# A change to a kernel

A Trainium2 kernel in Tile. Each change is traced through the code before it is run; then its result is given, and at the end why.

## The inputs

From the reference program:

~~~python
D_MODEL = 1024
BATCH = 1
SEQ = 512
DEPTH = 1
MEM_LEN = 256
MIX_WIDTH = D_MODEL
HGRN_WIDTH = MIX_WIDTH // 2
MLSTM_WIDTH = MIX_WIDTH - HGRN_WIDTH
HGRN_HEADS = 4
HGRN_HEAD_DIM = HGRN_WIDTH // HGRN_HEADS
MLSTM_HEADS = 4
MLSTM_HEAD_DIM = MLSTM_WIDTH // MLSTM_HEADS
CONV_WIDTH = 5
XATTN_HEADS = 4
XATTN_HEAD_DIM = D_MODEL // XATTN_HEADS
D_FF = 4 * D_MODEL
CHUNK = 64
NORM_EPS = 1e-6
MLSTM_FGATE_BIAS = 3.0
IN_SPLITS = (HGRN_WIDTH, HGRN_WIDTH, HGRN_WIDTH, HGRN_WIDTH, HGRN_WIDTH,
             MLSTM_WIDTH, MLSTM_WIDTH, MLSTM_WIDTH, MLSTM_WIDTH,
             MLSTM_HEADS, MLSTM_HEADS, MLSTM_HEADS, MLSTM_HEADS)
D_IN = 5 * HGRN_WIDTH + 4 * MLSTM_WIDTH + 4 * MLSTM_HEADS
kernel_name = "bidir_hgrn2_mlstm_hybrid_encoder"
_drawn_inputs = setup_inputs
def setup_inputs(seed: int = 0) -> dict:
    key = jax.random.key(seed)
    ks = jax.random.split(key, 20)
    def nrm(k, shape, scale):
        return jax.random.normal(k, shape, jnp.float32) * scale
    def gain(k, shape):
        return 1.0 + 0.05 * jax.random.normal(k, shape, jnp.float32)
    fgate_offset = jnp.concatenate([jnp.zeros((D_IN - 2 * MLSTM_HEADS,), jnp.float32),
                                    jnp.full((2 * MLSTM_HEADS,), MLSTM_FGATE_BIAS, jnp.float32)])
    return {
        "x": nrm(ks[0], (BATCH, SEQ, D_MODEL), 1.0),
        "mem": nrm(ks[1], (BATCH, MEM_LEN, D_MODEL), 1.0),
        "norm_mix": gain(ks[2], (DEPTH, D_MODEL)),
        "norm_xattn": gain(ks[3], (DEPTH, D_MODEL)),
        "norm_mem": gain(ks[4], (DEPTH, D_MODEL)),
        "norm_mlp": gain(ks[5], (DEPTH, D_MODEL)),
        "norm_final": gain(ks[6], (D_MODEL,)),
        "w_in": nrm(ks[7], (DEPTH, D_MODEL, D_IN), D_MODEL ** -0.5),
        "b_in": nrm(ks[8], (DEPTH, D_IN), 0.02) + fgate_offset,
        "hgrn_lb_logits": nrm(ks[9], (2, DEPTH, HGRN_WIDTH), 0.5),
        "hgrn_norm": gain(ks[10], (DEPTH, HGRN_WIDTH)),
        "mlstm_conv_w": nrm(ks[11], (DEPTH, CONV_WIDTH, 2 * MLSTM_WIDTH), CONV_WIDTH ** -0.5),
        "mlstm_conv_b": nrm(ks[12], (DEPTH, 2 * MLSTM_WIDTH), 0.02),
        "mlstm_norm": gain(ks[13], (DEPTH, MLSTM_WIDTH)),
        "w_out": nrm(ks[14], (DEPTH, MIX_WIDTH, D_MODEL), MIX_WIDTH ** -0.5),
        "w_xq": nrm(ks[15], (DEPTH, D_MODEL, D_MODEL), D_MODEL ** -0.5),
        "w_xkv": nrm(ks[16], (DEPTH, D_MODEL, 2 * D_MODEL), D_MODEL ** -0.5),
        "w_xo": nrm(ks[17], (DEPTH, D_MODEL, D_MODEL), D_MODEL ** -0.5),
        "w_up": nrm(ks[18], (DEPTH, D_MODEL, D_FF), D_MODEL ** -0.5),
        "w_down": nrm(ks[19], (DEPTH, D_FF, D_MODEL), D_FF ** -0.5),
    }
def setup_inputs(seed=0):
    import zlib
    import numpy as np
    out = dict(_drawn_inputs(seed))
    spreads = {}
    factors = {'norm_xattn': 8.0,
     'norm_mem': 8.0,
     'hgrn_norm': 2.713,
     'mlstm_conv_b': 8.0,
     'mlstm_norm': 3.136,
     'norm_mlp': 6.197}
    for name, (base, spread) in spreads.items():
        noise = np.random.default_rng([zlib.crc32(name.encode()), seed]).standard_normal(out[name].shape)
        drawn = base * np.exp(spread * noise) if base else spread * noise
        out[name] = __import__('jax').numpy.asarray(drawn.astype(out[name].dtype))
    for name, factor in factors.items():
        out[name] = (out[name] * factor).astype(out[name].dtype)
    return out
~~~

## The kernel

This version passes the check below. Parts that the changes do not touch are left out, as marked.

~~~python
from contextlib import ExitStack
import numpy as np
import concourse.bass as bass
import concourse.tile as tile
from concourse import mybir
from concourse._compat import with_exitstack
F32 = mybir.dt.float32
F32R = mybir.dt.float32r
U8 = mybir.dt.uint8
AF = mybir.ActivationFunctionType
ALU = mybir.AluOpType
AX = mybir.AxisListType
PSUM = bass.MemoryType.PSUM
P = 128
S = 512
D = 1024
M = 256
KT = D // P
NT = S // P
NH = 4
EPS = 1e-6
NEG = -1.0e30
KSCALE = float(128 ** -0.5)
XSCALE = float(256 ** -0.5)
V_XATTN, V_MEM, V_MLP = 0, 8, 16
V_Q, V_FF, V_FB, V_G = 24, 28, 32, 36
V_MQK, V_MO, V_GATE = 40, 48, 52
V_HN, V_MN = 53, 57
V_CW, V_CB, V_LB = 61, 101, 109
NV = 117
C_ID, C_MF, C_MB, C_SEL, NC1 = 0, 128, 256, 384, 392
C_INC, C_SUF, C_ISUF, C_PRE, C_ONE = 0, 128, 256, 384, 512
NC_ = NC1 + 640
LEVELS = (1, 2, 4, 8, 16, 32, 64)
def _split_order():
    def d(m, c0, n):
        return [("d", m, 0, c0 + P * i) for i in range(n)]
    def t(m, k0, c0, n=4):
        return [("t", m, k0 + 2 * i, c0) for i in range(n)]
    seq = t("in", 0, 1536)
# ... lines 41 to 54 left out
SEQ = _split_order()
SIDX = {key: i for i, key in enumerate(SEQ)}
@with_exitstack
def trunk(ctx: ExitStack, tc: tile.TileContext, x, mem, wpk, wgate, vec, cst, lmask, rmask, rows, out):
    nc = tc.nc
    sb = ctx.enter_context(tc.tile_pool(name="sb", bufs=1))
    psm = ctx.enter_context(tc.tile_pool(name="psm", bufs=4, space=PSUM))
    pss = ctx.enter_context(tc.tile_pool(name="pss", bufs=4, space=PSUM))
    v, sc, gp, pe = nc.vector, nc.scalar, nc.gpsimd, nc.tensor
    cnt = [0]
    def nm(s):
        cnt[0] += 1
        return f"{s}_{cnt[0]}"
    def T(tag, w, bufs, dt=F32):
        return sb.tile([P, w], dt, tag=tag, name=nm(tag), bufs=bufs)
    def mmb():
        return psm.tile([P, 512], F32, tag="mm", name=nm("mm"))
    def smb():
        return pss.tile([P, 512], F32, tag="sm", name=nm("sm"))
    def tiny(w):
        return sb.tile([P, w], F32, tag=f"tiny{w}", name=nm("tiny"), bufs=2 if w == 8 else 6)
    def ap(t, off, *dims):
        a = t[:, :]
        return bass.AP(a.tensor, a.offset + off, [list(a.ap[0])] + [list(d) for d in dims])
    A16 = lambda: T("as", 2560, 2)
    A4 = lambda dt=F32: T("a4", 1024, 11, dt)
    T2 = lambda: T("t2", 516, 5)
    G4 = lambda dt=F32: T("gate", 1024, 2, dt)
    VV = lambda: T("vv", 516, 8)
    XT = lambda: [T("xT", 4096, 2, F32R) for _ in range(2)]
    YT1 = lambda: T("yT", 1024, 8, F32R)
    hl = lambda t: (t[:, 0:512], t[:, 512:1024])
    cs = sb.tile([P, NC1], F32, name="cs")
    vc = sb.tile([P, NV], F32, name="vc")
    lm = sb.tile([P, len(LEVELS) * P], U8, name="lm")
    ident = cs[:, C_ID:C_ID + P]
    gmix = G4()
    xin = [A16(), A16()]
    xtile = [xin[t // 2][:, (t % 2) * 1024:(t % 2) * 1024 + 1024] for t in range(4)]
    misc = sb.tile([P, 64], F32, name="misc")
    nh = misc[:, 0:1]
    nh0 = misc[:, 1:2]
    gp.memset(nh0, -0.5)
    sc.activation(nh, nh0, AF.Copy)
    def load_x(t):
        nc.sync.dma_start(out=xtile[t], in_=x[t * P:t * P + P, :])
    load_x(0)
    nc.scalar.dma_start(out=gmix, in_=rows[0:1, :].to_broadcast([P, D]))
    nc.scalar.dma_start(out=cs, in_=cst[:, 0:NC1])
    def small_setup():
        lmf = A4()
        nc.sync.dma_start(out=vc, in_=vec)
        nc.sync.dma_start(out=lmf[:, 0:len(LEVELS) * P], in_=lmask)
        v.tensor_copy(lm, lmf[:, 0:len(LEVELS) * P])
        v.tensor_copy(selr, cs[:, C_SEL:C_SEL + 8])
        le, lr = tiny(8), tiny(8)
        lg = vc[:, V_LB:V_LB + 8]
        v.tensor_tensor(out=le, in0=lg, in1=lg, op=ALU.subtract)
        sc.activation(le, le, AF.Exp)
        v.reciprocal(lr, le)
        v.tensor_tensor(out=le, in0=le, in1=lr, op=ALU.mult)
        v.tensor_tensor(out=lb[:, 0:8], in0=le, in1=le, op=ALU.subtract)
        v.tensor_scalar(out=lb[:, 8:16], in0=lb[:, 0:8], scalar1=-1.0, scalar2=1.0, op0=ALU.mult, op1=ALU.add)
        v.tensor_scalar(out=negb, in0=vc[:, V_FF:V_FF + 8], scalar1=-1.0, scalar2=None, op0=ALU.mult)
    selr = sb.tile([P, 8], F32R, name="selr")
    lb = misc[:, 10:26]
    negb = misc[:, 2:10]
    def rstd_of(ss, w, n):
        ms = tiny(w)
        v.tensor_scalar(out=ms, in0=ss, scalar1=1.0 / n, scalar2=EPS, op0=ALU.mult, op1=ALU.add)
        r = tiny(w)
        gp.tensor_tensor(out=r, in0=ms, in1=nh.to_broadcast([P, w]), op=ALU.pow)
        return r, ms
    st_tiles, hl_tiles = {}, {}
    def load(i):
        if i >= len(SEQ) or i in st_tiles:
            return
        t = T("st", 1024, 3)
        nc.sync.dma_start(out=t, in_=wpk[i])
        st_tiles[i] = t
    def split(i):
        if i >= len(SEQ) or i in hl_tiles:
            return
        load(i)
        s = st_tiles[i]
        hi, lo = T("wh", 1024, 3, F32R), T("wl", 1024, 3, F32R)
        split_out(hi, lo, s)
        hl_tiles[i] = (hi, lo)
    def weights(key):
        i = SIDX[key]
        with tc.high_priority():
            for n in range(i, i + 3):
                split(n)
            load(i + 3)
        return hl_tiles[i]
    def split_out(dst_hi, dst_lo, src):
        sc.activation(dst_hi, src, AF.Copy)
        v.tensor_tensor(out=dst_lo, in0=src, in1=dst_hi.bitcast(F32), op=ALU.subtract)
    def mm3(ps, ah, al, bh, bl, first, last):
        pe.matmul(ps, lhsT=ah, rhs=bh, start=first, stop=False)
        pe.matmul(ps, lhsT=ah, rhs=bl, start=False, stop=False)
        pe.matmul(ps, lhsT=al, rhs=bh, start=False, stop=last)
    def xk(tiles, n=512):
        o = []
        for k in range(8):
            t = tiles[k // 4]
            b = (k % 4) * 2 * n
            o.append((t[:, b:b + n], t[:, b + n:b + 2 * n]))
        return o
    def proj_d(mat, c0, xs, n=512, count=2):
        for j in range(count):
            wh, wl = weights(("d", mat, 0, c0 + P * j))
            ps = mmb()
            for k in range(8):
                z = slice(k * P, k * P + P)
                mm3(ps[:, :n], wh[:, z], wl[:, z], xs[k][0], xs[k][1], k == 0, k == 7)
            yield ps
    def proj_t(mat, k0, c0, xs, ntile=4, mid=None, late=False):
        acc = [mmb() for _ in range(ntile)]
        def part(t, q, w):
            for k in range(2):
                kk = 2 * q + k
                xh, xl = xs[kk][0][:, t * P:t * P + P], xs[kk][1][:, t * P:t * P + P]
                z = slice(k * 512, k * 512 + 512)
                mm3(acc[t], xh, xl, w[0][:, z], w[1][:, z], kk == 0, kk == 7)
        for q in range(2 if late else 3):
            if q == 2 and mid is not None:
                mid()
            w = weights(("t", mat, k0 + 2 * q, c0))
            for t in range(ntile):
                part(t, q, w)
        tail = [(q, weights(("t", mat, k0 + 2 * q, c0))) for q in range(2 if late else 3, 4)]
        for t in range(ntile):
            for q, w in tail:
                part(t, q, w)
            yield t, acc[t]
    xT = XT()
    load(0)
# ... lines 193 to 195 left out
    load_x(3)
    junk = G4()
    for t in range(4):
        xt = xtile[t]
        ss = tiny(1)
        sc.activation(junk, xt, AF.Square, accum_out=ss)
        r, _ = rstd_of(ss, 1, D)
        for g in range(2):
            xg = xt[:, g * 512:g * 512 + 512]
            v.scalar_tensor_tensor(out=xg, in0=xg, scalar=r, in1=gmix[:, g * 512:g * 512 + 512], op0=ALU.mult, op1=ALU.mult)
            ps = smb()
            for k in range(4):
                pe.transpose(ps[:, k * P:k * P + P], xg[:, k * P:k * P + P], ident)
            p3 = ps[:, :].rearrange("p (k t) -> p k t", t=P)
            hi = ap(xT[g], t * P, [1024, 4], [1, P])
            lo = ap(xT[g], 512 + t * P, [1024, 4], [1, P])
            split_out(hi, lo, p3)
        if t == 0:
            split(0)
    small_setup()
    xs = xk(xT)
    vh = []
    def bias_row(i):
        b = T2()
        nc.sync.dma_start(out=b[:, 0:512], in_=rows[1 + i // 2:2 + i // 2, (i % 2) * 512:(i % 2) * 512 + 512].to_broadcast([P, 512]))
        return b
    bvh = bias_row(0)
    for t, ps in proj_t("in", 0, 1536, xs):
        d = VV()
        v.tensor_tensor(out=d[:, 0:512], in0=ps, in1=bvh[:, 0:512], op=ALU.add)
        vh.append(d)
    ys = [hl(YT1()) for _ in range(8)]
    def hgrn_evac(p, which, psums, st):
        for j, ps in psums:
            h = 2 * p + j
            if which == 0:
                sg = T2()
                bq = vc[:, V_Q + h:V_Q + h + 1]
                sc.activation(sg[:, 0:512], ps, AF.Sigmoid, bias=bq)
                qt = T2()
                v.scalar_tensor_tensor(out=qt[:, 0:512], in0=ps, scalar=bq, in1=sg[:, 0:512], op0=ALU.add, op1=ALU.mult)
                st[h] = {"q": qt}
            else:
                dr = which - 1
                s_ = st[h]
                if dr == 0:
                    s_["f"], s_["k"] = A4(), A4()
                z = slice(dr * 512, dr * 512 + 512)
                c = dr * 4 + h
                sg = s_["f"][:, z]
                sc.activation(sg, ps, AF.Sigmoid, bias=vc[:, V_FF + c:V_FF + c + 1])
                kk = s_["k"][:, z]
                sc.activation(kk, ps, AF.Sigmoid, bias=negb[:, c:c + 1], scale=-1.0)
                oml, lbc = lb[:, 8 + c:9 + c], lb[:, c:c + 1]
                v.tensor_scalar(out=sg, in0=sg, scalar1=oml, scalar2=lbc, op0=ALU.mult, op1=ALU.add)
                v.tensor_scalar(out=kk, in0=kk, scalar1=oml, scalar2=None, op0=ALU.mult)
    def hgrn_chain(h, s_):
        q, f, k = s_["q"], s_["f"], s_["k"]
        q2 = A4()
        v.tensor_tensor(out=q2[:, 0:512], in0=q[:, 0:512], in1=f[:, 512:1024], op=ALU.mult)
        v.tensor_tensor(out=q2[:, 512:1024], in0=q[:, 0:512], in1=f[:, 0:512], op=ALU.mult)
        A = A16()
        Adiag = ap(A, 0, [512 + P, 4], [1, P])
        kc = T2()
        v.tensor_tensor(out=kc[:, 0:512], in0=k[:, 0:512], in1=k[:, 512:1024], op=ALU.add)
        ps = smb()
        for w in range(4):
            z = slice(w * P, w * P + P)
            pe.matmul(ps[:, z], lhsT=kc[:, z], rhs=q[:, z], start=True, stop=True)
        sc.activation(Adiag, ps[:, :].rearrange("p (w t) -> p w t", t=P), AF.Copy)
        yield
        for li, L in enumerate(LEVELS):
            nb = 512 // (2 * L)
            kc = T2()
            sc.activation(kc[:, 0:512].rearrange("p (b e j) -> p b e j", e=2, j=L),
                          ap(k, 0, [2 * L, nb], [512 + L, 2], [1, L]), AF.Copy)
            ps = smb()
            for w in range(4):
                z = slice(w * P, w * P + P)
                pe.matmul(ps[:, z], lhsT=kc[:, z],
                          rhs=ap(q2, w * P, [2 * L, P // (2 * L)], [512 + L, 2], [1, L]), start=True, stop=True)
            v.copy_predicated(Adiag, lm[:, li * P:li * P + P].unsqueeze(1).to_broadcast([P, 4, P]),
                              ps[:, :].rearrange("p (w t) -> p w t", t=P))
            update(q2, k, f, L)
            yield
        ps = smb()
        for b in range(2):
            w0, w1 = slice(b * 256, b * 256 + P), slice(b * 256 + P, b * 256 + 256)
            pe.matmul(ps[:, b * 256 + P:b * 256 + 256], lhsT=k[:, w0], rhs=q2[:, 512 + b * 256 + P:512 + b * 256 + 256], start=True, stop=True)
            pe.matmul(ps[:, b * 256:b * 256 + P], lhsT=k[:, 512 + b * 256 + P:512 + b * 256 + 256], rhs=q2[:, w0], start=True, stop=True)
        sc.activation(ap(A, P, [1024 + 256, 2], [1, P]), ap(ps, P, [256, 2], [1, P]), AF.Copy)
        sc.activation(ap(A, 512, [1024 + 256, 2], [1, P]), ap(ps, 0, [256, 2], [1, P]), AF.Copy)
        update(q2, k, f, 128)
        yield
        for dr in range(2):
            ps = smb()
            for i in range(2):
                if dr == 0:
                    pe.matmul(ps[:, i * 256:i * 256 + 256], lhsT=k[:, i * P:i * P + P], rhs=q2[:, 768:1024], start=True, stop=True)
                else:
                    pe.matmul(ps[:, i * 256:i * 256 + 256], lhsT=k[:, 768 + i * P:768 + i * P + P], rhs=q2[:, 0:256], start=True, stop=True)
            dst = ap(A, 256, [512, 2], [1, 256]) if dr == 0 else ap(A, 1024, [512, 2], [1, 256])
            sc.activation(dst, ps[:, :].rearrange("p (i t) -> p i t", t=256), AF.Copy)
        yield
        ps = smb()
        for t in range(4):
            for s in range(4):
                pe.matmul(ps[:, t * P:t * P + P], lhsT=A[:, s * 512 + t * P:s * 512 + t * P + P],
                          rhs=vh[s][:, h * P:h * P + P], start=(s == 0), stop=(s == 3))
        o = T2()
        sc.activation(o[:, 0:512], ps, AF.Copy)
        yield
        yield from head_out(o, s_["gate"], V_HN + h, h)
    def update(q2, k, f, L):
        nb = 512 // (2 * L)
# ... lines 311 to 326 left out
    def head_out(o, gate, gcol, idx):
        junk = T2()
        ss = tiny(4)
        for t in range(4):
            z = slice(t * P, t * P + P)
            sc.activation(junk[:, z], o[:, z], AF.Square, accum_out=ss[:, t:t + 1])
        r, _ = rstd_of(ss, 4, P)
        v.tensor_tensor(out=o[:, 0:512].rearrange("p (t e) -> p t e", e=P),
                        in0=o[:, 0:512].rearrange("p (t e) -> p t e", e=P),
                        in1=r.unsqueeze(2).to_broadcast([P, 4, P]), op=ALU.mult)
        ps = smb()
        for t in range(4):
            z = slice(t * P, t * P + P)
            pe.transpose(ps[:, z], o[:, z], ident)
        v.scalar_tensor_tensor(out=gate, in0=ps, scalar=vc[:, gcol:gcol + 1], in1=gate, op0=ALU.mult, op1=ALU.mult)
        split_out(ys[idx][0], ys[idx][1], gate)
        yield
    ml = {}
    def gates_proj():
        gst = T("st", 1024, 3)
        nc.sync.dma_start(out=gst[:, 0:1024], in_=wgate)
        gh, gl = T("wh", 1024, 3, F32R), T("wl", 1024, 3, F32R)
        split_out(gh, gl, gst)
        ps = mmb()
        for k in range(8):
            z = slice(k * P, k * P + P)
            mm3(ps, gh[:, z], gl[:, z], xs[k][0], xs[k][1], k == 0, k == 7)
        grow = A4()
        sc.activation(grow[:, 0:512], ps, AF.Identity, bias=vc[:, V_GATE:V_GATE + 1])
        ml["grow"] = grow
    def gates_chain():
        grow = ml["grow"]
        ps = smb()
        for t in range(4):
            pe.transpose(ps[:, t * P:t * P + P], grow[:, t * P:t * P + P], ident)
        gt = sb.tile([P, 64], F32, name="gt")
        v.tensor_copy(gt[:, :].rearrange("p (w g h) -> p w g h", g=4, h=4), ap(ps, 0, [P, 4], [32, 4], [1, 4]))
        ig = ap(gt, 0, [16, 4], [1, 8])
        z = ap(gt, 8, [16, 4], [1, 8])
        w3 = lambda t: t[:, :].rearrange("p (w c) -> p w c", c=8)
        az, u, s, s2, pl = tiny(32), tiny(32), tiny(32), tiny(32), tiny(32)
        v.scalar_tensor_tensor(out=w3(az), in0=z, scalar=-1.0, in1=z, op0=ALU.mult, op1=ALU.min)
        sc.activation(u, az, AF.Exp)
# ... lines 370 to 386 left out
        bd = sb.tile([P, 128], F32, name="bd")
# ... lines 388 to 407 left out
        ps = smb()
# ... lines 409 to 413 left out
        nc.sync.dma_start(out=rm[0:64, 0:512], in_=rmask)
        yield
        fm = A4()
        Fr, mr = fm[:, 0:512], fm[:, 512:1024]
        gp.memset(Fr[0:64, 0:512], 0.0)
        gp.memset(mr[0:64, 0:512], 0.0)
        def rows_ap(t, dr):
            a = t[0:4, 0:512] if dr == 0 else t[32:36, 0:512]
            if dr == 0:
                return a
            return bass.AP(a.tensor, a.offset + 511, [list(a.ap[0]), [-1, 512]])
        for dr in range(2):
            v.tensor_tensor_scan(out=rows_ap(mr, dr), data0=rows_ap(lrow, dr), data1=rows_ap(grow, dr),
                                 initial=0.0, op0=ALU.add, op1=ALU.max)
            v.tensor_tensor_scan(out=rows_ap(Fr, dr), data0=rows_ap(rm, dr), data1=rows_ap(lrow, dr),
                                 initial=0.0, op0=ALU.mult, op1=ALU.add)
        yield
        v.tensor_tensor(out=Fr[0:64, 0:512], in0=Fr[0:64, 0:512], in1=mr[0:64, 0:512], op=ALU.subtract)
        ar = sb.tile([64, 1024], F32R, name="ar")
        split_out(ar[:, 0:512], ar[:, 512:1024], Fr[0:64, 0:512])
        ml["ar"] = ar
        ps = smb()
        for t in range(4):
            pe.transpose(ps[:, t * 64:t * 64 + 64], mr[0:64, t * P:t * P + P], ident[0:64, 0:64])
        em = sb.tile([P, 32], F32, name="em")
        sc.activation(em[:, :].rearrange("p (w g h) -> p w g h", g=2, h=4), ap(ps, 0, [64, 4], [32, 2], [1, 4]), AF.Exp, scale=-1.0)
        ml["em"] = em
        yield
    mv = []
    def mv_proj():
        b = bias_row(1)
        for t, ps in proj_t("in", 0, 3584, xs):
            d = VV()
            gp.memset(ap(d, P, [129, 4], [1, 1]), 1.0)
            v.tensor_tensor(out=ap(d, 0, [129, 4], [1, P]), in0=ps[:, :].rearrange("p (h e) -> p h e", e=P),
                            in1=b[:, 0:512].rearrange("p (h e) -> p h e", e=P), op=ALU.add)
            mv.append(d)
            yield
    mq = {}
    def conv_evac(h, isk, ps):
        c = (4 if isk else 0) + h
        pad = T2()
        gp.memset(pad[:, 0:2], 0.0)
        gp.memset(pad[:, 514:516], 0.0)
        sc.activation(pad[:, 2:514], ps, AF.Identity, bias=vc[:, V_MQK + c:V_MQK + c + 1])
        acc = T2()
        a = acc[:, 0:512]
        cw = lambda j: vc[:, V_CW + j * 8 + c:V_CW + j * 8 + c + 1]
        v.tensor_scalar(out=a, in0=pad[:, 0:512], scalar1=cw(0), scalar2=vc[:, V_CB + c:V_CB + c + 1], op0=ALU.mult, op1=ALU.add)
        for j in range(1, 5):
            v.scalar_tensor_tensor(out=a, in0=pad[:, j:j + 512], scalar=cw(j), in1=a, op0=ALU.mult, op1=ALU.add)
        sg = pad[:, 0:512]
        sc.activation(sg, a, AF.Sigmoid)
        if not isk:
            mq[h] = A4()
        v.scalar_tensor_tensor(out=mq[h][:, isk * 512:isk * 512 + 512], in0=a, scalar=KSCALE if isk else 1.0,
                               in1=sg, op0=ALU.mult, op1=ALU.mult)
    def mlstm_chain(h, gate):
        q, k = mq[h][:, 0:512], mq[h][:, 512:1024]
        St = A16()
        bcol, ar, em = ml["bd"], ml["ar"], ml["em"]
        for dr in range(2):
            pa = smb()
            lw = selr[0:64, dr * 4 + h:dr * 4 + h + 1].to_broadcast([64, P])
            pe.matmul(pa, lhsT=lw, rhs=ar[:, 0:512], start=True, stop=False)
            pe.matmul(pa, lhsT=lw, rhs=ar[:, 512:1024], start=False, stop=True)
            am = T2()
            cm = cs[:, C_MF + dr * P:C_MF + dr * P + P]
            v.tensor_tensor(out=am[:, 0:512].rearrange("p (w t) -> p w t", t=P), in0=pa[:, :].rearrange("p (w t) -> p w t", t=P),
                            in1=cm.unsqueeze(1).to_broadcast([P, 4, P]), op=ALU.add)
            for ws in range(4):
                for wt in (range(ws, 4) if dr == 0 else range(0, ws + 1)):
                    gap = abs(wt - ws)
                    col = ws * 640 + ((wt - ws) * P if dr == 0 else (4 - ws) * P + wt * P)
                    src = (am if gap == 0 else pa)[:, wt * P:wt * P + P]
                    sc.activation(St[:, col:col + P], src, AF.Exp, bias=bcol(gap, ws, dr, h))
            yield
        for ws in range(4):
            ps = smb()
            pe.matmul(ps, lhsT=k[:, ws * P:ws * P + P], rhs=q, start=True, stop=True)
            nf = 512 - ws * P
            a = St[:, ws * 640:ws * 640 + nf]
            v.tensor_tensor(out=a, in0=a, in1=ps[:, ws * P:512], op=ALU.mult)
            a = St[:, ws * 640 + nf:ws * 640 + 640]
            v.tensor_tensor(out=a, in0=a, in1=ps[:, 0:(ws + 1) * P], op=ALU.mult)
            if ws % 2 == 1:
                yield
        ho = T2()
        for wt in range(4):
            ps = smb()
            for dr in range(2):
                wss = list(range(0, wt + 1)) if dr == 0 else list(range(wt, 4))
                for i, ws in enumerate(wss):
                    col = ws * 640 + ((wt - ws) * P if dr == 0 else (4 - ws) * P + wt * P)
                    pe.matmul(ps[:, dr * 129:dr * 129 + 129], lhsT=St[:, col:col + P], rhs=mv[ws][:, h * 129:h * 129 + 129],
                              start=(i == 0), stop=(i == len(wss) - 1))
            den = ap(ps, P, [129, 2], [1, 1])
            e2 = ap(em, wt * 8 + h, [4, 2], [1, 1])
            nd = tiny(2)
            n3 = nd[:, :].unsqueeze(2)
            v.tensor_scalar(out=n3, in0=den, scalar1=-1.0, scalar2=None, op0=ALU.mult)
            v.tensor_tensor(out=n3, in0=n3, in1=den, op=ALU.max)
            v.tensor_tensor(out=n3, in0=n3, in1=e2, op=ALU.max)
            rd = tiny(2)
            v.reciprocal(rd, nd)
            z = slice(wt * P, wt * P + P)
            sc.activation(ho[:, z], ps[:, 0:P], AF.Copy, scale=rd[:, 0:1])
            v.scalar_tensor_tensor(out=ho[:, z], in0=ps[:, 129:257], scalar=rd[:, 1:2], in1=ho[:, z], op0=ALU.mult, op1=ALU.add)
            if wt % 2 == 1:
                yield
        yield from head_out(ho, gate, V_MN + h, 4 + h)
    chains = []
    def step(n=1):
        for _ in range(n):
            for g in list(chains):
                try:
                    next(g)
                except StopIteration:
                    chains.remove(g)
    def drain():
        while chains:
            step()
    hst = {}
    def hgrn_proj(p):
        for which, g in enumerate((0, 512, 1024)):
            for j, ps in enumerate(proj_d("in", g + 256 * p, xs)):
                hgrn_evac(p, which, [(j, ps)], hst)
                step()
    def gate_proj(c0, bcol, silu):
        gt = G4()
        for j, ps in enumerate(proj_d("in", c0, xs)):
            g = gt[:, j * 512:j * 512 + 512]
            b = vc[:, bcol + j:bcol + j + 1]
            sc.activation(g, ps, AF.Sigmoid, bias=b)
            if silu:
                v.scalar_tensor_tensor(out=g, in0=ps, scalar=b, in1=g, op0=ALU.add, op1=ALU.mult)
            step()
        return gt
    def qk_proj(p):
        for isk in range(2):
            for j, ps in enumerate(proj_d("in", 2560 + 512 * isk + 256 * p, xs)):
                conv_evac(2 * p + j, isk, ps)
                step()
    gates_proj()
    chains.append(gates_chain())
    hgrn_proj(0)
    drain()
    def hgrn_start(p):
        gt = gate_proj(2048 + 256 * p, V_G + 2 * p, True)
        for j in range(2):
            hst[2 * p + j]["gate"] = gt[:, j * 512:j * 512 + 512]
            chains.append(hgrn_chain(2 * p + j, hst[2 * p + j]))
    def mlstm_start(p, gt):
        for j in range(2):
            chains.append(mlstm_chain(2 * p + j, gt[:, j * 512:j * 512 + 512]))
    hgrn_start(0)
    hgrn_proj(1)
    drain()
    hgrn_start(1)
    qk_proj(0)
    for _ in mv_proj():
        step(1)
    mo0 = gate_proj(4096, V_MO, False)
    drain()
    memT = [A4(F32R) for _ in range(4)]
    ms = [(memT[k // 2][:, (k % 2) * 512:(k % 2) * 512 + 256], memT[k // 2][:, (k % 2) * 512 + 256:(k % 2) * 512 + 512])
          for k in range(8)]
    mt = [A4(), A4()]
    for t in range(2):
        a = mt[t]
        nc.sync.dma_start(out=a, in_=mem[t * P:t * P + P, :])
        s2_ = tiny(2)
        for c in range(2):
            jk = smb()
            sc.activation(jk, a[:, c * 512:c * 512 + 512], AF.Square, accum_out=s2_[:, c:c + 1])
        ss = tiny(1)
        v.tensor_tensor(out=ss, in0=s2_[:, 0:1], in1=s2_[:, 1:2], op=ALU.add)
        r, _ = rstd_of(ss, 1, D)
        v.tensor_scalar(out=a, in0=a, scalar1=r, scalar2=None, op0=ALU.mult)
    for k in range(8):
        ps = smb()
        for t in range(2):
            pe.transpose(ps[:, t * P:t * P + P], mt[t][:, k * P:k * P + P], ident)
        g = vc[:, V_MEM + k:V_MEM + k + 1]
        hi, lo = ms[k]
        sc.activation(hi, ps[:, 0:256], AF.Copy, scale=g)
        v.scalar_tensor_tensor(out=lo, in0=ps[:, 0:256], scalar=g, in1=hi.bitcast(F32), op0=ALU.mult, op1=ALU.subtract)
    mlstm_start(0, mo0)
    qk_proj(1)
    mo1 = gate_proj(4352, V_MO + 2, False)
    drain()
    mlstm_start(1, mo1)
    kT = [A4(F32R) for _ in range(4)]
    for i in range(4):
        for j, ps in enumerate(proj_d("kv", 256 * i, ms, 256)):
            split_out(kT[i][:, j * 512:j * 512 + 256], kT[i][:, j * 512 + 256:j * 512 + 512], ps[:, :256])
            step()
    drain()
    mvx = {}
    for c in range(2):
        for t, ps in proj_t("kv", 0, 1024 + 512 * c, ms, 2):
            d = A4(F32R)
            split_out(d[:, 0:512], d[:, 512:1024], ps)
            mvx[t, c] = d
    xr = {}
    for c in range(2):
        for t in range(4):
            xr[t, c] = VV()[:, 0:512]
            nc.sync.dma_start(out=xr[t, c], in_=x[t * P:t * P + P, c * 512:c * 512 + 512])
    def stats(ssum, t, c):
        junk = T2()
        sc.activation(junk[:, 0:512], xr[t, c], AF.Square, accum_out=ssum[:, 2 * t + c:2 * t + c + 1])
    def proj_res(mat, k0, src, tgt, st, mid=None):
        for c in range(2):
            for t, ps in proj_t(mat, k0, 512 * c, src, mid=mid if c == 0 else None):
                v.tensor_tensor(out=xr[t, c], in0=ps, in1=xr[t, c], op=ALU.add)
                stats(st, t, c)
                transp(tgt, t, c)
    def transp(tgt, t, c):
        dst, gcol = tgt
        ps = smb()
        for k in range(4):
            pe.transpose(ps[:, k * P:k * P + P], xr[t, c][:, k * P:k * P + P], ident)
        for k in range(4):
            g = vc[:, gcol + 4 * c + k:gcol + 4 * c + k + 1]
            hi = dst[c][:, k * 1024 + t * P:k * 1024 + t * P + P]
            lo = dst[c][:, k * 1024 + 512 + t * P:k * 1024 + 512 + t * P + P]
            sc.activation(hi, ps[:, k * P:k * P + P], AF.Copy, scale=g)
            v.scalar_tensor_tensor(out=lo, in0=ps[:, k * P:k * P + P], scalar=g, in1=hi.bitcast(F32), op0=ALU.mult, op1=ALU.subtract)
    def rstd_tok(st, n=1.0):
        s4 = tiny(4)
        v.tensor_tensor(out=s4[:, :].unsqueeze(2), in0=ap(st, 0, [2, 4], [1, 1]), in1=ap(st, 1, [2, 4], [1, 1]), op=ALU.add)
        ms_ = tiny(4)
        v.tensor_scalar(out=ms_, in0=s4, scalar1=1.0 / D, scalar2=EPS, op0=ALU.mult, op1=ALU.add)
        return ms_
    st1 = misc[:, 26:34]
    x2T = XT()
    proj_res("out", 0, ys, (x2T, V_XATTN), st1)
    x2 = xk(x2T)
    ms1 = rstd_tok(st1)
    esc = misc[:, 50:58]
    gp.tensor_tensor(out=esc[:, 0:4], in0=ms1, in1=nh.to_broadcast([P, 4]), op=ALU.pow)
    v.tensor_scalar(out=esc[:, 0:4], in0=esc[:, 0:4], scalar1=XSCALE, scalar2=None, op0=ALU.mult)
    v.tensor_scalar(out=esc[:, 4:8], in0=esc[:, 0:4], scalar1=-1.0, scalar2=None, op0=ALU.mult)
    os_ = [None] * 8
    qd = {}
    def xq_proj(h):
        qd[h] = []
        for ps in proj_d("xq", 256 * h, x2):
            d = YT1()
            split_out(d[:, 0:512], d[:, 512:1024], ps)
            qd[h].append(d)
    pT, pp = {}, {}
    def scores(h):
        pp[h] = [smb(), smb()]
        for t in range(4):
            ps = smb()
            for j in range(2):
                qh, ql = qd[h][j][:, t * P:t * P + P], qd[h][j][:, 512 + t * P:512 + t * P + P]
                kh, kl = kT[h][:, j * 512:j * 512 + 256], kT[h][:, j * 512 + 256:j * 512 + 512]
                mm3(ps[:, 0:256], qh, ql, kh, kl, j == 0, j == 1)
            mx = tiny(1)
            v.tensor_reduce(out=mx, in_=ps[:, 0:256], op=ALU.max, axis=AX.X)
            v.tensor_tensor(out=mx, in0=mx, in1=esc[:, 4 + t:5 + t], op=ALU.mult)
            pr = T2()
            sm = tiny(1)
            sc.activation(pr[:, 0:256], ps[:, 0:256], AF.Exp, bias=mx, scale=esc[:, t:t + 1], accum_out=sm)
            rs = tiny(1)
            v.reciprocal(rs, sm)
            v.tensor_scalar(out=pr[:, 0:256], in0=pr[:, 0:256], scalar1=rs, scalar2=None, op0=ALU.mult)
            for j in range(2):
                pe.transpose(pp[h][j][:, t * P:t * P + P], pr[:, j * P:j * P + P], ident)
        pT[h] = T("as", 2560, 2, F32R)
        for j in range(2):
            split_out(pT[h][:, j * 1024:j * 1024 + 512], pT[h][:, j * 1024 + 512:j * 1024 + 1024], pp[h][j])
    def pv(h, bank=mmb):
        for j in range(2):
            ps = bank()
            for kt in range(2):
                vt = mvx[kt, h // 2]
                e0 = (h % 2) * 256 + j * P
                mm3(ps, vt[:, e0:e0 + P], vt[:, 512 + e0:512 + e0 + P], pT[h][:, kt * 1024:kt * 1024 + 512],
                    pT[h][:, kt * 1024 + 512:kt * 1024 + 1024], kt == 0, kt == 1)
            d = YT1()
            split_out(d[:, 0:512], d[:, 512:1024], ps)
            os_[2 * h + j] = hl(d)
    xq_proj(0)
    for h in range(4):
        if h < 3:
            xq_proj(h + 1)
        scores(h)
        if h > 0:
            pv(h - 1)
    st2 = misc[:, 34:42]
    x3T = XT()
    proj_res("xo", 0, os_, (x3T, V_MLP), st2, lambda: pv(3, smb))
    x3 = xk(x3T)
    ms2 = rstd_tok(st2)
    r2 = misc[:, 58:62]
    v.reciprocal(r2, ms2)
    pending = []
    def finish(t, r):
        sc.activation(xr[t, 0], xr[t, 0], AF.Copy, scale=r)
        nc.sync.dma_start(out=out[t * P:t * P + P, 0:512], in_=xr[t, 0])
        z = xr[t, 1]
        v.scalar_tensor_tensor(out=z, in0=z, scalar=r, in1=gfin[:, 512:1024], op0=ALU.mult, op1=ALU.mult)
        nc.scalar.dma_start(out=out[t * P:t * P + P, 512:1024], in_=z)
    st3 = misc[:, 42:50]
    for f in range(4):
        if f % 2 == 0:
            act = [hl(YT1()) for _ in range(8)]
        else:
            act = [hl(A4(F32R)) for _ in range(8)]
        for i in range(4):
            for j, ps in enumerate(proj_d("up", 1024 * f + 256 * i, x3)):
                rl = T2()[:, 0:512]
                sc.activation(rl, ps, AF.Relu)
                v.tensor_tensor(out=rl, in0=rl, in1=rl, op=ALU.mult)
                split_out(act[2 * i + j][0], act[2 * i + j][1], rl)
        for c in range(2):
            fin = f == 3
            if fin and c == 0:
                gfin = G4()
                nc.sync.dma_start(out=gfin, in_=rows[3:4, :].to_broadcast([P, D]))
            for t, ps in proj_t("down", 8 * f, 512 * c, act, late=fin and c == 1):
                z = xr[t, c]
                v.scalar_tensor_tensor(out=z, in0=ps, scalar=r2[:, t:t + 1], in1=z, op0=ALU.mult, op1=ALU.add)
                if not fin:
                    continue
                stats(st3, t, c)
                if c == 0:
                    v.tensor_tensor(out=z, in0=z, in1=gfin[:, 0:512], op=ALU.mult)
                    continue
                s1 = tiny(1)
                v.tensor_tensor(out=s1, in0=st3[:, 2 * t:2 * t + 1], in1=st3[:, 2 * t + 1:2 * t + 2], op=ALU.add)
                r, _ = rstd_of(s1, 1, D)
                pending.append((t, r))
                if len(pending) > 1:
                    finish(*pending.pop(0))
    finish(*pending.pop(0))
def _consts():
    i = np.arange(P)
    tau, s = i[:, None], i[None, :]
    c = np.zeros((P, NC_), np.float32)
    c[:, C_ID:C_ID + P] = tau == s
    c[:, NC1 + C_INC:NC1 + C_INC + P] = tau <= s
    c[:, NC1 + C_SUF:NC1 + C_SUF + P] = tau > s
    c[:, NC1 + C_ISUF:NC1 + C_ISUF + P] = tau >= s
    c[:, NC1 + C_PRE:NC1 + C_PRE + P] = tau < s
    c[:, NC1 + C_ONE:NC1 + C_ONE + P] = 1.0
    c[:, C_MF:C_MF + P] = np.where(tau <= s, 0.0, NEG)
    c[:, C_MB:C_MB + P] = np.where(tau >= s, 0.0, NEG)
    for j in range(8):
        c[j if j < 4 else 28 + j, C_SEL + j] = 1.0
    lmask = np.zeros((P, len(LEVELS) * P), np.float32)
    for n, L in enumerate(LEVELS):
        lmask[:, n * P:n * P + P] = (tau // (2 * L) == s // (2 * L)) & (tau // L != s // L)
    rmask = np.ones((64, S), np.float32)
    rmask[:32, 0::P] = 0.0
    rmask[32:, P - 1::P] = 0.0
    return c, lmask, rmask
def kernel(**inputs):
    import concourse.bacc as _bacc
    from concourse.bass_utils import run_bass_kernel_spmd as _run
    g = {k: np.asarray(a) for k, a in inputs.items()}
    f32 = np.float32
    x, mem = g["x"][0], g["mem"][0]
    mats = {"in": g["w_in"][0], "kv": g["w_xkv"][0], "out": g["w_out"][0], "xq": g["w_xq"][0],
            "xo": g["w_xo"][0], "up": g["w_up"][0], "down": g["w_down"][0]}
    wpk = np.empty((len(SEQ), P, 1024), f32)
    for i, (kind, m, k0, c0) in enumerate(SEQ):
        W = mats[m]
# ... lines 786 to 797 left out
    def put(c, a):
        a = np.asarray(a).reshape(-1, P)
        vec[:, c:c + a.shape[0]] = a.T
# ... lines 801 to 817 left out
    rows = np.zeros((4, D), f32)
    rows[0] = g["norm_mix"][0]
    rows[1, 0:512] = b_in[1536:2048]
    rows[1, 512:1024] = b_in[3584:4096]
    rows[3] = g["norm_final"]
    nc = _bacc.Bacc("TRN2", target_bir_lowering=False, num_devices=1)
    arrays, args = {}, []
    for name, a in (("x", x), ("mem", mem), ("wpk", wpk), ("wgate", wgate), ("vec", vec), ("cst", cst),
# ... lines 826 to 828 left out
        args.append(nc.dram_tensor(f"in_{name}", a.shape, mybir.dt.from_np(a.dtype), kind="ExternalInput").ap())
    o = nc.dram_tensor("out_0", (S, D), F32, kind="ExternalOutput").ap()
# ... lines 831 to 835 left out
~~~

## The check

Each version is built for the chip and then run in the instruction-level simulator with its race detector on. The run must end, and the outputs must be finite and agree with the reference within bounds. A version can fail by a data race, a semaphore race, a deadlock, NaN or inf, wrong values, a read of memory that it has not written, or a refusal by the build. The simulator fills memory that was never written with NaN and refuses most reads of bytes that still belong to an earlier tile. Tile gives a tile its slot at its first write; tiles of one tag take their slots in the order in which the code first writes them, while other ready work may be reordered; a deadlock over slots is found when the kernel is built. The race detector takes semaphore waits and drains, with what follows from them, as order. Queue order serves between TensorE's matmuls and transposes, except in the row-tile case below; on another engine it does not order a compute instruction's write after an earlier compute instruction's read, whatever the distance. It also counts as data races, when nothing orders them, two engines on one PSUM bank and 32-partition quadrant, reads included; two matmuls from different row tiles of one tiling mode into one bank and quadrant; and two Pool instructions in which different Q7 cores both read or both write the same 16 partitions, the cores being counted from each operand's start partition. A wait on an engine's compute instruction covers its earlier compute instructions. Most reads of SBUF or PSUM bytes last written under another tensor's name are refused, padding included.

## Change 1, to the kernel above

~~~diff
--- before.py
+++ after.py
@@ -1,4 +1,5 @@
 from contextlib import ExitStack
+from itertools import chain
 import numpy as np
 import concourse.bass as bass
 import concourse.tile as tile
@@ -88,7 +89,7 @@
     vc = sb.tile([P, NV], F32, name="vc")
     lm = sb.tile([P, len(LEVELS) * P], U8, name="lm")
     ident = cs[:, C_ID:C_ID + P]
-    gmix = G4()
+    grow1 = G4()
     xin = [A16(), A16()]
     xtile = [xin[t // 2][:, (t % 2) * 1024:(t % 2) * 1024 + 1024] for t in range(4)]
     misc = sb.tile([P, 64], F32, name="misc")
@@ -99,14 +100,18 @@
     def load_x(t):
         nc.sync.dma_start(out=xtile[t], in_=x[t * P:t * P + P, :])
     load_x(0)
-    nc.scalar.dma_start(out=gmix, in_=rows[0:1, :].to_broadcast([P, D]))
+    nc.scalar.dma_start(out=grow1[0:1, :], in_=rows[0:1, :])
     nc.scalar.dma_start(out=cs, in_=cst[:, 0:NC1])
+    one1 = misc[0:1, 63:64]
+    gp.memset(one1, 1.0)
+    gmix = [mmb(), mmb()]
+    for g in range(2):
+        pe.matmul(gmix[g], lhsT=one1.to_broadcast([1, P]), rhs=grow1[0:1, g * 512:g * 512 + 512], start=True, stop=True)
     def small_setup():
         lmf = A4()
         nc.sync.dma_start(out=vc, in_=vec)
         nc.sync.dma_start(out=lmf[:, 0:len(LEVELS) * P], in_=lmask)
         v.tensor_copy(lm, lmf[:, 0:len(LEVELS) * P])
-        v.tensor_copy(selr, cs[:, C_SEL:C_SEL + 8])
         le, lr = tiny(8), tiny(8)
         lg = vc[:, V_LB:V_LB + 8]
         v.tensor_tensor(out=le, in0=lg, in1=lg, op=ALU.subtract)
@@ -115,6 +120,7 @@
         v.tensor_tensor(out=le, in0=le, in1=lr, op=ALU.mult)
         v.tensor_tensor(out=lb[:, 0:8], in0=le, in1=le, op=ALU.subtract)
         v.tensor_scalar(out=lb[:, 8:16], in0=lb[:, 0:8], scalar1=-1.0, scalar2=1.0, op0=ALU.mult, op1=ALU.add)
+        v.tensor_copy(selr, cs[:, C_SEL:C_SEL + 8])
         v.tensor_scalar(out=negb, in0=vc[:, V_FF:V_FF + 8], scalar1=-1.0, scalar2=None, op0=ALU.mult)
     selr = sb.tile([P, 8], F32R, name="selr")
     lb = misc[:, 10:26]
@@ -178,11 +184,13 @@
                 z = slice(k * 512, k * 512 + 512)
                 mm3(acc[t], xh, xl, w[0][:, z], w[1][:, z], kk == 0, kk == 7)
         for q in range(2 if late else 3):
-            if q == 2 and mid is not None:
-                mid()
+            if mid is not None:
+                mid(q)
             w = weights(("t", mat, k0 + 2 * q, c0))
             for t in range(ntile):
                 part(t, q, w)
+        if mid is not None:
+            mid(3)
         tail = [(q, weights(("t", mat, k0 + 2 * q, c0))) for q in range(2 if late else 3, 4)]
         for t in range(ntile):
             for q, w in tail:
@@ -202,7 +210,7 @@
         r, _ = rstd_of(ss, 1, D)
         for g in range(2):
             xg = xt[:, g * 512:g * 512 + 512]
-            v.scalar_tensor_tensor(out=xg, in0=xg, scalar=r, in1=gmix[:, g * 512:g * 512 + 512], op0=ALU.mult, op1=ALU.mult)
+            v.scalar_tensor_tensor(out=xg, in0=xg, scalar=r, in1=gmix[g], op0=ALU.mult, op1=ALU.mult)
             ps = smb()
             for k in range(4):
                 pe.transpose(ps[:, k * P:k * P + P], xg[:, k * P:k * P + P], ident)
@@ -334,6 +342,7 @@
         v.tensor_tensor(out=o[:, 0:512].rearrange("p (t e) -> p t e", e=P),
                         in0=o[:, 0:512].rearrange("p (t e) -> p t e", e=P),
                         in1=r.unsqueeze(2).to_broadcast([P, 4, P]), op=ALU.mult)
+        yield
         ps = smb()
         for t in range(4):
             z = slice(t * P, t * P + P)
@@ -442,13 +451,12 @@
     mv = []
     def mv_proj():
         b = bias_row(1)
-        for t, ps in proj_t("in", 0, 3584, xs):
+        for t, ps in proj_t("in", 0, 3584, xs, mid=lambda q: step()):
             d = VV()
             gp.memset(ap(d, P, [129, 4], [1, 1]), 1.0)
             v.tensor_tensor(out=ap(d, 0, [129, 4], [1, P]), in0=ps[:, :].rearrange("p (h e) -> p h e", e=P),
                             in1=b[:, 0:512].rearrange("p (h e) -> p h e", e=P), op=ALU.add)
             mv.append(d)
-            yield
     mq = {}
     def conv_evac(h, isk, ps):
         c = (4 if isk else 0) + h
@@ -525,7 +533,7 @@
     chains = []
     def step(n=1):
         for _ in range(n):
-            for g in list(chains):
+            for g in chains[:2]:
                 try:
                     next(g)
                 except StopIteration:
@@ -568,13 +576,13 @@
             chains.append(mlstm_chain(2 * p + j, gt[:, j * 512:j * 512 + 512]))
     hgrn_start(0)
     hgrn_proj(1)
-    drain()
     hgrn_start(1)
     qk_proj(0)
-    for _ in mv_proj():
-        step(1)
+    mv_proj()
     mo0 = gate_proj(4096, V_MO, False)
-    drain()
+    mlstm_start(0, mo0)
+    qk_proj(1)
+    mo1 = gate_proj(4352, V_MO + 2, False)
     memT = [A4(F32R) for _ in range(4)]
     ms = [(memT[k // 2][:, (k % 2) * 512:(k % 2) * 512 + 256], memT[k // 2][:, (k % 2) * 512 + 256:(k % 2) * 512 + 512])
           for k in range(8)]
@@ -598,23 +606,19 @@
         hi, lo = ms[k]
         sc.activation(hi, ps[:, 0:256], AF.Copy, scale=g)
         v.scalar_tensor_tensor(out=lo, in0=ps[:, 0:256], scalar=g, in1=hi.bitcast(F32), op0=ALU.mult, op1=ALU.subtract)
-    mlstm_start(0, mo0)
-    qk_proj(1)
-    mo1 = gate_proj(4352, V_MO + 2, False)
-    drain()
     mlstm_start(1, mo1)
     kT = [A4(F32R) for _ in range(4)]
     for i in range(4):
         for j, ps in enumerate(proj_d("kv", 256 * i, ms, 256)):
             split_out(kT[i][:, j * 512:j * 512 + 256], kT[i][:, j * 512 + 256:j * 512 + 512], ps[:, :256])
             step()
-    drain()
     mvx = {}
     for c in range(2):
-        for t, ps in proj_t("kv", 0, 1024 + 512 * c, ms, 2):
+        for t, ps in proj_t("kv", 0, 1024 + 512 * c, ms, 2, mid=lambda q: step()):
             d = A4(F32R)
             split_out(d[:, 0:512], d[:, 512:1024], ps)
             mvx[t, c] = d
+    drain()
     xr = {}
     for c in range(2):
         for t in range(4):
@@ -657,56 +661,66 @@
     v.tensor_scalar(out=esc[:, 4:8], in0=esc[:, 0:4], scalar1=-1.0, scalar2=None, op0=ALU.mult)
     os_ = [None] * 8
     qd = {}
-    def xq_proj(h):
+    def xattn_chain(h):
+        sp = [smb(), smb()]
+        for t in range(4):
+            ps = sp[t // 2][:, (t % 2) * 256:(t % 2) * 256 + 256]
+            for j in range(2):
+                qh, ql = qd[h][j][:, t * P:t * P + P], qd[h][j][:, 512 + t * P:512 + t * P + P]
+                kh, kl = kT[h][:, j * 512:j * 512 + 256], kT[h][:, j * 512 + 256:j * 512 + 512]
+                mm3(ps, qh, ql, kh, kl, j == 0, j == 1)
+        mx, sm, rs = tiny(4), tiny(4), tiny(4)
+        prs = []
+        for u in range(2):
+            v.tensor_reduce(out=mx[:, 2 * u:2 * u + 2], in_=sp[u][:, :].rearrange("p (t k) -> p t k", k=256), op=ALU.max, axis=AX.X)
+            v.tensor_tensor(out=mx[:, 2 * u:2 * u + 2], in0=mx[:, 2 * u:2 * u + 2], in1=esc[:, 4 + 2 * u:6 + 2 * u], op=ALU.mult)
+            pr = T2()
+            for i in range(2):
+                t = 2 * u + i
+                sc.activation(pr[:, i * 256:i * 256 + 256], sp[u][:, i * 256:i * 256 + 256], AF.Exp, bias=mx[:, t:t + 1],
+                              scale=esc[:, t:t + 1], accum_out=sm[:, t:t + 1])
+            v.reciprocal(rs[:, 2 * u:2 * u + 2], sm[:, 2 * u:2 * u + 2])
+            for i in range(2):
+                z = pr[:, i * 256:i * 256 + 256]
+                v.tensor_scalar(out=z, in0=z, scalar1=rs[:, 2 * u + i:2 * u + i + 1], scalar2=None, op0=ALU.mult)
+            prs.append(pr)
+        yield
+        pp = [smb(), smb()]
+        for t in range(4):
+            for j in range(2):
+                c = (t % 2) * 256 + j * P
+                pe.transpose(pp[j][:, t * P:t * P + P], prs[t // 2][:, c:c + P], ident)
+        pT = T("as", 2560, 2, F32R)
+        for j in range(2):
+            split_out(pT[:, j * 1024:j * 1024 + 512], pT[:, j * 1024 + 512:j * 1024 + 1024], pp[j])
+        yield
+        for j in range(2):
+            ps = mmb() if h < 2 else smb()
+            for kt in range(2):
+                vt = mvx[kt, h // 2]
+                e0 = (h % 2) * 256 + j * P
+                mm3(ps, vt[:, e0:e0 + P], vt[:, 512 + e0:512 + e0 + P], pT[:, kt * 1024:kt * 1024 + 512],
+                    pT[:, kt * 1024 + 512:kt * 1024 + 1024], kt == 0, kt == 1)
+            d = YT1()
+            split_out(d[:, 0:512], d[:, 512:1024], ps)
+            os_[2 * h + j] = hl(d)
+    for h in range(4):
         qd[h] = []
         for ps in proj_d("xq", 256 * h, x2):
             d = YT1()
             split_out(d[:, 0:512], d[:, 512:1024], ps)
             qd[h].append(d)
-    pT, pp = {}, {}
-    def scores(h):
-        pp[h] = [smb(), smb()]
-        for t in range(4):
-            ps = smb()
-            for j in range(2):
-                qh, ql = qd[h][j][:, t * P:t * P + P], qd[h][j][:, 512 + t * P:512 + t * P + P]
-                kh, kl = kT[h][:, j * 512:j * 512 + 256], kT[h][:, j * 512 + 256:j * 512 + 512]
-                mm3(ps[:, 0:256], qh, ql, kh, kl, j == 0, j == 1)
-            mx = tiny(1)
-            v.tensor_reduce(out=mx, in_=ps[:, 0:256], op=ALU.max, axis=AX.X)
-            v.tensor_tensor(out=mx, in0=mx, in1=esc[:, 4 + t:5 + t], op=ALU.mult)
-            pr = T2()
-            sm = tiny(1)
-            sc.activation(pr[:, 0:256], ps[:, 0:256], AF.Exp, bias=mx, scale=esc[:, t:t + 1], accum_out=sm)
-            rs = tiny(1)
-            v.reciprocal(rs, sm)
-            v.tensor_scalar(out=pr[:, 0:256], in0=pr[:, 0:256], scalar1=rs, scalar2=None, op0=ALU.mult)
-            for j in range(2):
-                pe.transpose(pp[h][j][:, t * P:t * P + P], pr[:, j * P:j * P + P], ident)
-        pT[h] = T("as", 2560, 2, F32R)
-        for j in range(2):
-            split_out(pT[h][:, j * 1024:j * 1024 + 512], pT[h][:, j * 1024 + 512:j * 1024 + 1024], pp[h][j])
-    def pv(h, bank=mmb):
-        for j in range(2):
-            ps = bank()
-            for kt in range(2):
-                vt = mvx[kt, h // 2]
-                e0 = (h % 2) * 256 + j * P
-                mm3(ps, vt[:, e0:e0 + P], vt[:, 512 + e0:512 + e0 + P], pT[h][:, kt * 1024:kt * 1024 + 512],
-                    pT[h][:, kt * 1024 + 512:kt * 1024 + 1024], kt == 0, kt == 1)
-            d = YT1()
-            split_out(d[:, 0:512], d[:, 512:1024], ps)
-            os_[2 * h + j] = hl(d)
-    xq_proj(0)
-    for h in range(4):
-        if h < 3:
-            xq_proj(h + 1)
-        scores(h)
-        if h > 0:
-            pv(h - 1)
+            step()
+        chains.append(xattn_chain(h))
+        step()
+    def xo_mid(q):
+        if q == 3:
+            drain()
+        else:
+            step()
     st2 = misc[:, 34:42]
     x3T = XT()
-    proj_res("xo", 0, os_, (x3T, V_MLP), st2, lambda: pv(3, smb))
+    proj_res("xo", 0, os_, (x3T, V_MLP), st2, xo_mid)
     x3 = xk(x3T)
     ms2 = rstd_tok(st2)
     r2 = misc[:, 58:62]
@@ -735,7 +749,12 @@
             if fin and c == 0:
                 gfin = G4()
                 nc.sync.dma_start(out=gfin, in_=rows[3:4, :].to_broadcast([P, D]))
-            for t, ps in proj_t("down", 8 * f, 512 * c, act, late=fin and c == 1):
+            guard = ExitStack()
+            gen = proj_t("down", 8 * f, 512 * c, act, late=fin and c == 1)
+            first = next(gen)
+            if fin and c == 1:
+                guard.enter_context(tc.manual_schedule(engines={mybir.EngineType.DVE, mybir.EngineType.Activation}))
+            for t, ps in chain([first], gen):
                 z = xr[t, c]
                 v.scalar_tensor_tensor(out=z, in0=ps, scalar=r2[:, t:t + 1], in1=z, op0=ALU.mult, op1=ALU.add)
                 if not fin:
@@ -750,7 +769,9 @@
                 pending.append((t, r))
                 if len(pending) > 1:
                     finish(*pending.pop(0))
-    finish(*pending.pop(0))
+                if t == 3:
+                    finish(*pending.pop(0))
+            guard.close()
 def _consts():
     i = np.arange(P)
     tau, s = i[:, None], i[None, :]
~~~

### Trace

1. The diff in order.
   - `chain` is imported.
   - `gmix` becomes two "mm" banks, filled by matmuls from a one-row `grow1` (tag "gate") and `one1` (`misc` column 63).
   - The `selr` copy moves down inside `small_setup`.
   - `proj_t` calls `mid(q)` every trip and `mid(3)` before the tail.
   - The norm reads `gmix[g]` from PSUM.
   - `head_out` gains a `yield` between the normalisation and the transposes.
   - `mv_proj` steps chains through `mid` and is a plain function.
   - `step` advances only `chains[:2]`.
   - The drain before `hgrn_start(1)` and several later drains go, and `mlstm_start(0)`, `qk_proj(1)` and `mo1` move ahead of the memory block.
   - Cross-attention becomes `xattn_chain` (tags "sm", "t2", "as", "yT", "tiny4").
   - The last down projection runs under `tc.manual_schedule`, with `finish` moved into the loop.

2. The gain broadcast. `grow1[0:1, :]` is DMA-written on partition 0 and only that row is read. `one1 = misc[0:1, 63:64]` is memset by `gp` first; the other `misc` columns in use end at 61. The matmul has K=1, M=128, N=512: one 2 KiB bank of fp32, both operands fp32 starting at partition 0. The norm then has `in0` in SBUF and one tensor input in PSUM, which the Trainium skill's PSUM page allows for VectorE. A product with 1.0 keeps the gain. `gmix` holds two of four "mm" banks until the t=3 norm. `proj_t` then wants four, and their release depends on no "mm" tile, so this closes.

3. The `selr` move. `cs` is loaded before, and the first reader is `mlstm_chain`, far later. Closed.

4. Which chains are live when `hgrn_start(1)` runs? The drain after `hgrn_proj(0)` remains, so `gates_chain` is finished there. `hgrn_start(0)` appends h0 and h1 after its own `gate_proj`, so `chains = [h0, h1]` with no calls made.
   `hgrn_proj(1)` steps once per evacuation: 3 × 2 = 6 calls for each.
   `hgrn_start(1)` now follows without a drain: `gate_proj` steps twice, making 8 calls, then h2 and h3 are appended. `chains[:2]` is still h0, h1, so h2 and h3 do not start.

5. What each call of `hgrn_chain` does. Call 1 is the diagonal, ending at the first `yield`. Calls 2 to 8 are the seven `LEVELS`. Call 9 is the 128 blocks with `update(q2, k, f, 128)`. Call 10 is the `for dr` loop. Call 11 writes `o = T2()`. Call 12 enters `head_out`: `junk = T2()`, squares, `rstd_of`, the scaling of `o`, and the new `yield`. Call 13 transposes `o`, its last read. Call 14 ends the chain.

6. "a4" slots (11) at that point. With h0 and h1 past call 8, `f`, `k`, `q2` for each make 6, and `f`, `k` for h2 and h3 make 4, total 10. `mq[0]` makes 11, which fits. After call 9 the two `f` tiles have no further printed use; `mq[1]` then fits. The body of `update` is left out, so any temporary of its own is not counted. The "gate" tag has `gt` of pair 0 and of pair 1: 2 of 2. "as" has A of h0 and h1: 2 of 2.

7. "t2" slots (`T("t2", 516, 5)`) through `qk_proj(0)`. The question is whether five suffice with h2 and h3 waiting.
   - `hgrn_proj(1)` wrote `qt = T2()` for h2 and h3, stored as `st[h] = {"q": qt}`. Their last read is call 1 of h2 and h3, `rhs=q[:, z]`. Neither has started: 2 live.
   - isk=0, j=0: `pad`, `acc` bring 4 live, both free at the end; step is call 9 of h0 and h1.
   - isk=0, j=1: 4 again; step is call 10.
   - isk=1, j=0: 4 again; step is call 11. h0 writes its `o`, h1 writes its `o`: 4 live, q(h2), q(h3), o(h0), o(h1).
   - isk=1, j=1: `conv_evac(1, 1, ps)` writes `pad` with `gp.memset(pad[:, 0:2], 0.0)`: 5 live. Then `acc = T2()` is first written by `v.tensor_scalar(out=a, in0=pad[:, 0:512], ...)`: a sixth.

8. Can any of the five be released before that write through reordering of ready work? Each holder is tested.
   - `pad` is read by the `scalar_tensor_tensor` taps and reused as `sg`, all dependent on `acc`.
   - o(h0) and o(h1) are released only after the transposes in call 13. Those read `o` scaled by `r`, which comes from `ss`, which the Square activations produce while writing `junk = T2()` of call 12. That `junk` is a "t2" tile first written after `acc` in the code, so it cannot take a slot before `acc`.
   - q(h2) and q(h3) are released by the diagonal matmul with `lhsT=kc[:, z]`, where `kc = T2()` in call 1 of h2 and h3 is again later than `acc` in the tag.
   
   So all five holders wait on a "t2" tile ordered at or behind `acc`, and `acc` waits on one of them. This cycle does not depend on timing.

9. A check on whether the step count could be off by one. If call 11 fell one step later, `acc` would fit, so the count matters. `LEVELS = (1, 2, 4, 8, 16, 32, 64)` has seven entries; each loop trip yields once; one yield precedes them; the block section, the dr section and the `o` section yield once each: 1+7+1+1+1 = 11. Steps before the last `conv_evac`: 6 from `hgrn_proj(1)`, 2 from `gate_proj`, 3 from `qk_proj(0)`: 11. The two counts meet. In the earlier code the drain emptied h0 and h1 first, and h2 and h3 consumed their `q` at their first call in `qk_proj(0)`, so this pile-up did not exist.

10. Remaining places, briefly. `xattn_chain` writes all four slices of `mx`, `sm`, and `rs` before reading, and accumulates with `start` on columns of a shared bank: each pair's group finishes before the next begins, so bits cleared by the second `first_mm` harm nothing. `esc[:, 4 + 2 * u:6 + 2 * u]` stays inside 8 columns. At the tail, `finish` runs at t=1, 2, 3 and once more at t=3, covering t=0 to 3. What `tc.manual_schedule` does beyond its name is not shown in the printed lines.

11. Weighing. The "t2" cycle at the last `conv_evac` of `qk_proj(0)` is met on every schedule, and the build meets it before any run. No earlier refusal or race was found in the norm, the broadcast or the gate work. The forecast is a deadlock over slots found when the kernel is built.

Verdict before the run: it deadlocks (chance of passing: 4 in 100).

### Result

The version deadlocked.

~~~text
DeadlockException: Deadlock detected!
Tile vv_573_3210 (needed by I-3211, InstDMACopy from kernel.py::626) is waiting for a slot of tag 'vv' of pool 'sb' (bufs=8); all of that tag's slots are held by vv_279_1642, vv_280_1651, vv_281_1660, vv_282_1669, vv_56_312, vv_57_320, vv_58_328, vv_59_336.
Tile t2_239_1442 (needed by I-1443, InstTensorScalarPtr from kernel.py::470) is waiting for a slot of tag 't2' of pool 'sb' (bufs=5); all of that tag's slots are held by t2_132_778, t2_146_837, t2_231_1386, t2_233_1405, t2_238_1438.
Tile mm_287_1679 (needed by I-1680, InstMatmult from kernel.py::160) is waiting for a slot of tag 'mm' of pool 'psm' (bufs=4); all of that tag's slots are held by mm_249_1474, mm_250_1475, mm_251_1476, mm_252_1477.
Tile wh_292_1727 (needed by I-1729, InstActivation from kernel.py::157) is waiting for a slot of tag 'wh' of pool 'sb' (bufs=3); all of that tag's slots are held by wh_269_1578, wh_276_1630, wh_284_1673.
Tile st_313_1851 (needed by I-1852, InstDMACopy from kernel.py::139) is waiting for a slot of tag 'st' of pool 'sb' (bufs=3); all of that tag's slots are held by st_286_1677, st_294_1731, st_302_1785.
If the tiles on a line above must be live at the same time, raise bufs= for their tag or give some of them another tag.
  line 852, in kernel: with tile.TileContext(nc) as tc:
~~~

## Trying a fix

Steps 7 and 8 found this cycle: t2_239_1442 at I-1443 is `acc`; t2_132_778 and t2_146_837 are the waiting `q` tiles, t2_231_1386 and t2_233_1405 the two `o`, t2_238_1438 `pad`. The removed `drain()` before `hgrn_start(1)` set it off.

~~~diff
--- before.py
+++ after.py
@@ -577,4 +577,5 @@
     hgrn_start(0)
     hgrn_proj(1)
+    drain()
     hgrn_start(1)
     qk_proj(0)
~~~

With heads 0 and 1 finished, heads 2 and 3 consume `q` at the first step of `qk_proj(0)`, so "t2" holds at most four whole-call tiles. Later counts fit: "a4" peaks at 10, with `memT` released before the last `mvx` write, and "yT" reaches 8 of 8. The pair of `mq` tiles is freed before `kT[1]`. The unprinted body of `update` and `tc.manual_schedule` remain the risks. Chance of passing: 80 in 100.

The patched version passed the check.

The run confirms that restoring this `drain()` closes the cycle and that the check finds no second fault behind it. The patched version was not run on a chip. The patch cures the fault for the check. It puts the last eight calls of heads 0 and 1 ahead of `hgrn_start(1)` in the code; in the failing version they fell within `hgrn_start(1)`, `qk_proj(0)` and `mv_proj()`. The other removed drains stay out, and no other printed place needs mending. The forecast's slot counts were not read out.

## Why change 1 failed

The rule comes from the check: tiles of one tag are first written in code order, so a full tag cannot advance when every holder's release needs a tile at or behind the one that waits. Before the change, the `drain()` after `hgrn_proj(1)` protected these lines: heads 0 and 1 had released their `o` before the first `conv_evac`, and the next step started heads 2 and 3, which read their `q`. With the drain gone, `chains[:2]` stayed heads 0 and 1, so heads 2 and 3 did not start and their `q` tiles stayed held.

On a chip. The build stops while the instructions are being ordered, so no program exists and nothing reaches a chip.

The trace in hindsight. Steps 7 to 9 decided it, and they hold: the five holders, the waits behind `acc`, and 11 calls met by 11 steps.

The tag list for `xattn_chain` in step 1 is incomplete: it leaves out "mm", which `ps = mmb() if h < 2 else smb()` uses for the first two heads.

Step 6 left out whatever `update` allocates; the message lists no "a4" wait. Step 10 left `tc.manual_schedule` open; the patched version keeps it, as it keeps the gain broadcast and `xattn_chain`, and passed, so those doubts are settled for this check.

To carry over. When a drain is removed or a stepper is limited to the first few generators, count the calls each live generator has had at every later allocation, and list which tiles started and unstarted generators still hold in a shared tag. Then check whether each holder's release needs the waiting tile or a later one of that tag, directly or through a wait on another tag.
